# A change to a kernel

A Trainium2 kernel in raw Bass. Each change is traced through the code before it is run; then its result is given, and at the end why.

## The inputs

From the reference program:

~~~python
D_MODEL = 1024
BATCH = 1
SEQ = 256
DEPTH = 2
CHUNK = 64
N_MIXERS = 2
POOL_WINDOWS = (2, 4, 8, 16)
POOL_GROUPS = len(POOL_WINDOWS)
POOL_GW = D_MODEL // POOL_GROUPS
N_HEADS = 16
HEAD_DIM = D_MODEL // N_HEADS
LEFT_CHUNKS = 8
BAND_CHUNKS = LEFT_CHUNKS + 1
BAND = BAND_CHUNKS * CHUNK
REL_CLIP = 256
D_FF = 2816
CONV_W = 3
N_A = (DEPTH + 1) // 2
N_B = DEPTH // 2
EPS = 1e-6
DEPTH_2 = 1
RET_HEADS = 8
RET_DK = 64
RET_DV = 128
RET_CHUNK = 128
ROPE_BASE = 10000.0
SB_HEADS = 8
SB_DH = 64
SB_BLOCK = 128
PEER_HEADS = 8
N_KEYS = 128
N_EXPERTS = N_KEYS * N_KEYS
PEER_TOPK = 16
PEER_DKEY = 256
PEER_CHUNK = 128
RET_QK = RET_HEADS * RET_DK
RET_V = RET_HEADS * RET_DV
SB_W = SB_HEADS * SB_DH
IN_SIZES = (RET_QK, RET_QK, RET_V, RET_V, SB_W, SB_W, SB_W, D_MODEL, D_MODEL)
IN_WIDTH = sum(IN_SIZES)
_drawn_inputs = setup_inputs
def setup_inputs(seed=0):
    out = dict(first_inputs(seed))
    for name, value in second_inputs(seed + 1).items():
        if name != "x":
            out[name + "_2"] = value
    return out
def setup_inputs(seed=0):
    import zlib
    import numpy as np
    out = dict(_drawn_inputs(seed))
    spreads = {}
    factors = {'attn_q_norm': 8.0,
     'attn_k_norm': 8.0,
     'attn_rel_bias': 3.495,
     'ffn_conv_b': 3.16,
     'norm_attn_2': 3.824,
     'ret_q_norm_2': 7.126,
     'ret_k_norm_2': 7.228,
     'ret_group_norm_2': 20.917,
     'sb_q_norm_2': 32.76,
     'sb_k_norm_2': 30.467,
     'norm_ffn_2': 28.128}
    for name, (base, spread) in spreads.items():
        noise = np.random.default_rng([zlib.crc32(name.encode()), seed]).standard_normal(out[name].shape)
        drawn = base * np.exp(spread * noise) if base else spread * noise
        out[name] = __import__('jax').numpy.asarray(drawn.astype(out[name].dtype))
    for name, factor in factors.items():
        out[name] = (out[name] * factor).astype(out[name].dtype)
    return out
~~~

## The kernel

This version passes the check below. Parts that the changes do not touch are left out, as marked.

~~~python
import math
from contextlib import ExitStack
import numpy as np
import concourse.bass as bass
from concourse import mybir
F = mybir.dt.float32
R = mybir.dt.float32r
U32 = mybir.dt.uint32
B16 = mybir.dt.bfloat16
ALU = mybir.AluOpType
ACT = mybir.ActivationFunctionType
AX = mybir.AxisListType.X
T = 256
D = 1024
KD = D // 128
FF = 2816
JF = FF // 128
EPS = 1e-6
# ... lines 19 to 71 left out
ORDER = _order()
N_BLOCKS = len(ORDER)
AT = {name: b for b, name in enumerate(ORDER)}
ENTRY = [0, AT["gate0", 0], AT["qk", 0], AT["gate1", 0], AT["sqk", 0], AT["pq", 0]]
GAIN = ["mix_norm0", "ffn_norm0", "mix_norm1", "ffn_norm1", "norm_attn_2", "norm_ffn_2"]
SECOND = [b + 1 for b in ENTRY[1:]]
ATT, MIX, PQ, UP, WP = AT["qk", 0], AT["sqk", 0], AT["pq", 0], AT["u", 0], AT["w", 0]
NQUAD = T // 4
ROUTED = 42
# ... lines 81 to 88 stand in the diff
for _b in range(N_BLOCKS):
# ... lines 90 to 96 stand in the diff
    _made[high_on_pool(_b)] += 1
    HIGH.append((high_on_pool(_b), _made[high_on_pool(_b)]))
# ... lines 99 to 115 stand in the diff
    return 4 * meets_before(c)
# ... lines 117 to 124 left out
SPANS = ((0, 128), (128, 384))
TURN_SLOT = {27: 0, 42: 1}
def build(nc, wall, par, con, xt, rel, keys, out):
    ctx = ExitStack()
    with ctx:
        def sb(name, shape, dt=F, where=None):
            return (where or ctx).enter_context(nc.sbuf_tensor(name, shape, dt))
        def sem(name):
            return ctx.enter_context(nc.semaphore(name))
# ... lines 134 to 138 left out
        NHALF, ONEC = sb("NHALF", [128, 2, 8]), sb("ONEC", [128, 1])
        RN = sb("RN", [128, T])
        SM = [sb(f"SM{i}", [128, 2]) for i in range(3)]
        bank = [ctx.enter_context(nc.psum_tensor(f"ps{i}", [128, 512], F)) for i in range(8)]
# ... lines 143 to 146 left out
        def acc(m, first=0):
# ... lines 148 to 154 left out
        NR = [sb(f"NR{i}", [128, 8, 2, 8], F, early) for i in range(3)]
# ... lines 156 to 161 left out
            FH, FL = sb("FH", [128, 3, T], R, ph), sb("FL", [128, 3, T], R, ph)
        with ExitStack() as ph:
            B = sb("B", [128, 16, 384], F, ph)
            Q, K = sb("Q", [128, KD, T], F, ph), sb("K", [128, KD, T], F, ph)
            VN = sb("VN", [128, 2, D], F, ph)
            SS, PT = sb("SS", [128, 16, 384], F, ph), sb("PT", [128, 16, 384], F, ph)
            MX, NM, SE, RC = (sb(n, [128, 32], F, ph) for n in ("MX", "NM", "SE", "RC"))
            with ExitStack() as sub:
                ANAT, ASQ = (sb(n, [128, 2, 2, 512], F, sub) for n in ("ANAT", "ASQ"))
            AH, AL = sb("AH", [128, KD, T], R, ph), sb("AL", [128, KD, T], R, ph)
        with ExitStack() as ph:
# ... lines 173 to 177 left out
            DEC = sb("DEC", [128, 8, 384], F, ph)
# ... lines 179 to 181 left out
            SBH, SBL = sb("SBH", [128, 4, T], R, ph), sb("SBL", [128, 4, T], R, ph)
            ZS, LS, NS = (sb(n, [128, 2, 768], F, ph) for n in ("ZS", "LS", "NS"))
            RP = sb("RP", [128, 2, T], F, ph)
# ... lines 185 to 190 stand in the diff
        early.close()
        with ExitStack() as ph:
            IOTA = sb("IOTA", [128, 128], F, ph)[:, :]
# ... lines 194 to 234 left out
        s_const, s_bs, s_xb, s_pn, s_pm = (sem(n) for n in ("s_const", "s_bs", "s_xb", "s_pn", "s_pm"))
        s_v0, s_a1, s_v1, s_cv, s_silu, s_srn, s_v3, s_gh, s_gl = (sem(n) for n in (
            "s_v0", "s_a1", "s_v1", "s_cv", "s_silu", "s_srn", "s_v3", "s_gh", "s_gl"))
        s_ev, s_evn, s_hsum, s_hms, s_hpow, s_hinv, s_htr, s_hrt, s_hsel, s_hfin = (sem(n) for n in (
            "s_ev", "s_evn", "s_hsum", "s_hms", "s_hpow", "s_hinv", "s_htr", "s_hrt", "s_hsel", "s_hfin"))
        s_em, s_nsq, s_nq, s_nred, s_nms, s_npw, s_niv, s_nsc, s_nt, s_nev = (sem(n) for n in (
# ... lines 241 to 248 stand in the diff
        s_xin, s_xn, s_qt, s_pqk, s_scm, s_sc, s_route, s_gt, s_rtr = (sem(n) for n in (
            "s_xin", "s_xn", "s_qt", "s_pqk", "s_scm", "s_sc", "s_route", "s_gt", "s_rtr"))
        s_oh, s_pd, s_pp, s_bt, s_mm, s_mc, s_gel, s_tmg, s_xo = (sem(n) for n in (
            "s_oh", "s_pd", "s_pp", "s_bt", "s_mm", "s_mc", "s_gel", "s_tmg", "s_xo"))
        def wait_low(eng, b):
            pool_made, n = LOW[b]
            eng.wait_ge(s_lop if pool_made else s_lo, n)
        def low(eng, b):
            pool_made, n = HIGH[b]
            eng.wait_ge(s_hip if pool_made else s_hi, n)
            wh, wl = WH[:, b % NSPLIT, :], WL[:, b % NSPLIT, :]
            ins = eng.tensor_tensor(wl, RAW[:, b % NRAW, :], wh.bitcast(F), ALU.subtract)
            ins.then_inc(s_lop if LOW[b][0] else s_lo, 1)
# ... lines 262 to 299 left out
        def pool_program(pool):
            def power(r):
                pool.wait_ge(s_ms, r + 1)
                pool.tensor_tensor(SM[0][:, :], SM[1][:, :], NHALF[:, 0, 0:2], ALU.pow).then_inc(s_pw, 1)
            def group_power(g):
# ... lines 305 to 311 stand in the diff
                pool.wait_ge(s_blk, b - NSPLIT + 1)
# ... lines 313 to 319 stand in the diff
            at_b, at_s = PCOL["pool_b"], PCOL["pool_scale"]
# ... lines 321 to 325 left out
            def ffn(l):
                for j in range(JF):
                    q = JF * l + j
                    pool.wait_ge(s_silu, q + 1)
# ... lines 330 to 351 stand in the diff
                low_if_mine(b + 2)
                if high_on_pool(b + 2):
                    high(b + 2)
        def scalar_program(act):
            def high(b):
                act.wait_ge(d_raw[b % NRAW], 16 * (b // NRAW + 1))
                if b >= NSPLIT:
                    act.wait_ge(s_blk, b - NSPLIT + 1)
                act.activation(WH[:, b % NSPLIT, :], RAW[:, b % NRAW, :], ACT.Copy).then_inc(s_hi, 1)
            def enter(r):
                b0 = ENTRY[r]
# ... lines 363 to 462 left out
            def exps(m):
                act.wait_ge(s_neg, m + 1)
                for i, (lo, hi) in enumerate(SPANS):
                    for a in range(2):
                        c, h = 4 * m + 2 * i + a, 2 * m + a
                        act.activation(SS[:, h, lo:hi], SS[:, h, lo:hi], ACT.Exp, bias=NM[:, c:c + 1],
                                       accum_out=SE[:, c:c + 1]).then_inc(s_exp, 1)
            def weights_copied(m):
# ... lines 471 to 484 stand in the diff
                if n == 24:
# ... lines 486 to 522 stand in the diff
                    act.wait_ge(s_rtl, 2 * m - 2)
                act.activation(LS[:, m % 2, 0:512], bank[2][:, :], ACT.Copy).then_inc(s_uy, 1)
            def retention_centred(m):
                act.wait_ge(s_u3, m + 1)
                act.activation(LS[:, m % 2, 0:512], bank[3][:, :], ACT.Copy).then_inc(s_uc, 1)
            def retention_high(m):
                for a in range(2):
                    h = 2 * m + a
                    act.wait_ge(s_ug, h + 1)
                    act.activation(RTH[:, h, :], LS[:, m % 2, T * a:T * a + T], ACT.Copy).then_inc(s_rth, 1)
# ... lines 533 to 540 stand in the diff
                if n == 24:
# ... lines 542 to 559 stand in the diff
                        act.activation(RG[:, 4 * k:4 * k + 4, :], RG[:, 4 * k:4 * k + 4, :], ACT.Silu).then_inc(s_rgs, 1)
                if n in GATED_SLOT:
# ... lines 562 to 645 left out
        def tensor_program(pe):
            def mm(o, l, r, start, stop):
                return pe.matmul(o, l, r, start=start, stop=stop, skip_group_check=True)
# ... lines 649 to 664 left out
            def block(b, o, hi=HH, lo=HL, per_k=None, half=None, done_k=None):
                wait_low(pe, b)
                project(b, o, hi, lo, KD, 0, per_k, half, done_k).then_inc(s_blk, 1)
            def accumulate(b, hi, lo, first=False, free=None, at=0):
                wait_low(pe, b)
                wh, wl = WH[:, b % NSPLIT, :], WL[:, b % NSPLIT, :]
                for m in range(KD):
                    if free is not None and m % 2 == 0:
# ... lines 673 to 683 stand in the diff
                        ins.then_inc(s_blk, 1)
                    elif i:
                        ins.then_inc(s_acc, 1)
# ... lines 687 to 735 left out
            def ffn(l):
                base = JF * l
# ... lines 738 to 740 left out
                for j in range(1, JF):
                    if j >= 2:
                        pe.wait_ge(s_v3, base + j - 1)
                    block(AT[f"val{l}", j], bank[5 + 2 * (j % 2)][:, 0:T])
                    if j < JF - 1:
                        pe.wait_ge(s_v0, base + j)
                        block(AT[f"gate{l}", j + 1], bank[4 + 2 * ((j + 1) % 2)][:, 0:T])
# ... lines 748 to 759 stand in the diff
                    pe.wait_ge(s_nsq, 2 * g + 2)
                if g == 0:
                    pe.wait_ge(s_ms, 3)
                elif g == 4:
                    pe.wait_ge(s_rn, 3)
                for i in range(2):
                    for j in range(4):
                        ins = pe.transpose(bank[NTR_BANK[g][i]][:, c128(j)], nat[:, g % 2, j % 2, c128(2 * i + j // 2)], IDENT)
                    ins.then_inc(s_nt, 1)
# ... lines 769 to 776 left out
            def turn(m):
                pe.wait_ge(s_prob, 4 * m + 4)
                if m:
                    pe.wait_ge(s_pt, 2 * m)
                for a in range(2):
                    for i in range(3):
# ... lines 783 to 803 stand in the diff
                b = ATT + n
                if n < 16:
                    if n == 8:
                        pe.wait_ge(s_nsq, 2)
# ... lines 808 to 815 left out
                elif n < 30:
                    m = n - 24
# ... lines 818 to 829 stand in the diff
                    scores(SCO_SLOT[n])
                for m in PV_SLOT.get(n, ()):
# ... lines 832 to 834 left out
# ... lines 835 to 841 stand in the diff
                    mm(o[:, T:384], SK[r, m, 128:T], SQ[r, m, 128:T], True, True).then_inc(s_z, 1)
# ... lines 843 to 860 stand in the diff
                    ins = mm(o[r, 128:T], SV[:, 1, 64 * h:64 * h + 64], l2[:, T:384], False, True)
                ins.then_inc(s_zv, 1)
            def retention_scores(m):
                pe.wait_ge(s_nev, 16)
# ... lines 865 to 877 stand in the diff
                for a in range(2):
                    h, o, st = 2 * m + a, T * a, ZS[:, m % 2, 384 * a:384 * a + 384]
# ... lines 880 to 907 left out
            for n in range(71):
# ... lines 909 to 948 left out
                elif n < 70:
                    m = 5 if n == 69 else (n - 58) // 2
# ... lines 951 to 972 stand in the diff
                        retention_values(m)
                    elif u == 2:
# ... lines 975 to 1044 left out
        def vector_program(dve):
            def tt(o, a, b, op):
                return dve.tensor_tensor(o, a, b, op)
            def stt(o, a, s, b, op0, op1):
                return dve.scalar_tensor_tensor(out=o, in0=a, scalar=s, in1=b, op0=op0, op1=op1)
# ... lines 1050 to 1057 stand in the diff
                    tt(SQN[:, 0:2, :], SQN[:, 0:2, :], SQN[:, 2 * k:2 * k + 2, :], ALU.add).then_inc(s_sum, 1)
                dve.wait_ge(s_sum, 4 * r + 3)
                tt(SQN[:, 0, :], SQN[:, 0, :], SQN[:, 1, :], ALU.add).then_inc(s_sum, 1)
# ... lines 1061 to 1073 left out
            def enter(r):
                b0 = ENTRY[r]
# ... lines 1076 to 1079 left out
                for m in range(KD):
                    if r >= 2:
# ... lines 1082 to 1085 left out
                        tt(XT[:, m, :], XT[:, m, :], acc(m, 4 if r == 3 else 0), ALU.add).then_inc(s_x, 1)
                    elif r == 1:
                        dve.wait_ge(s_xb, m + 1)
                        dve.wait_ge(s_pm, m + 1)
                        stt(XT[:, m, :], bank[(4 + m) % 8][:, 0:T], par_col("pool_scale", m), XT[:, m, :], ALU.mult,
# ... lines 1091 to 1104 stand in the diff
                    norm_mean(0, bank[7])
                    low(dve, 1)
# ... lines 1107 to 1121 left out
            def ffn(l):
# ... lines 1123 to 1148 left out
                for j in range(1, JF - 1):
                    if j > 1:
                        low(dve, AT[f"val{l}", j] + 2)
                    conv(j)
# ... lines 1153 to 1164 stand in the diff
            def take(n, o, src):
                dve.wait_ge(s_blk, n + 1)
                tt(o, src[:, 0:T], RN[:, :], ALU.mult).then_inc(s_ev, 1)
            def group_mean(g, squares):
                dve.wait_ge(s_nsq, 2 * g + 2)
                rt, ms, y = (x[:, g] for x in NR)
                dve.tensor_reduce(y, squares[:, g % 2].rearrange("p t (h d) -> p t h d", d=64), AX, ALU.add).then_inc(s_nred, 1)
                dve.wait_ge(s_nred, g + 1)
                dve.wait_ge(s_em, 1 + g // 4)
                stt(ms, y, 1.0 / 64, EM[:, :].unsqueeze(2).to_broadcast([128, 2, 8]), ALU.mult, ALU.add).then_inc(s_nms, 1)
            def eps_of_x(r):
                dve.wait_ge(s_ms, r + 1)
# ... lines 1177 to 1191 stand in the diff
                for t_ in range(2):
                    tt(heads(nat[:, g % 2, t_, :]), heads(src[t_]), NR[0][:, g, t_, :].unsqueeze(2).to_broadcast([128, 8, 64]),
                       ALU.mult).then_inc(s_nsc, 1)
            def biased(m):
                dve.wait_ge(s_mb, 2 * (m // 2) + 2)
                for a in range(2):
                    h, o = 2 * m + a, bank[SCO_BANK[a]]
                    dve.wait_ge(s_sco, h + 1)
                    for t_, (lo, hi) in enumerate(SPANS):
                        stt(SS[:, h, lo:hi], o[:, lo:hi], NR[0][:, 2 * (h // 8), t_, h % 8:h % 8 + 1], B[:, h, lo:hi], ALU.mult,
                            ALU.add).then_inc(s_bia, 1)
            def maxima(m):
                dve.wait_ge(s_bia, 4 * m + 4)
                for i, (lo, hi) in enumerate(SPANS):
                    c = 4 * m + 2 * i
# ... lines 1207 to 1263 stand in the diff
                dve.wait_ge(s_zn, m + 1)
                n2 = N.rearrange("p (a c) -> p a c", a=2)
                tt(n2, n2, NMASK[:, :].unsqueeze(1).to_broadcast([128, 2, 384]), ALU.mult).then_inc(s_zm, 1)
                stt(Z, Z, 0.0, L, ALU.min, ALU.subtract).then_inc(s_zs, 1)
            def stick_added(m):
                dve.wait_ge(s_zs, m + 1)
# ... lines 1270 to 1276 stand in the diff
                stt(l2, l2, -1.0, NMASK[:, :].unsqueeze(1).to_broadcast([128, 2, 384]), ALU.mult,
# ... lines 1278 to 1284 stand in the diff
                    c = PCOL[name]
# ... lines 1286 to 1288 left out
            def rotated(g, t_):
# ... lines 1290 to 1301 left out
                tt(o[:, :, 0:32], c[:, :, 0:32], s[:, :, 32:64], ALU.add).then_inc(s_rr, 1)
                tt(o[:, :, 32:64], c[:, :, 32:64], s[:, :, 0:32], ALU.add).then_inc(s_rr, 1)
# ... lines 1304 to 1310 stand in the diff
                tt(y, rt, rt, ALU.mult).then_inc(s_hinv, 1)
# ... lines 1312 to 1314 left out
                dve.tensor_scalar(y, y, -0.5, 1.5, ALU.mult, ALU.add).then_inc(s_hinv, 1)
                dve.wait_ge(s_hinv, 4 * m + 3)
                tt(rt, rt, y, ALU.mult).then_inc(s_hinv, 1)
            def value_normed(m):
                dve.wait_ge(s_hsel, m + 1)
                for a in range(2):
                    o = LS[:, m % 2, T * a:T * a + T]
                    stt(o, o, par_col("group_norm", 2 * m + a), bank[3][:, T * a:T * a + T], ALU.mult, ALU.mult).then_inc(s_hfin, 1)
# ... lines 1323 to 1331 stand in the diff
                for a in range(2):
                    y = LS[:, m % 2, T * a:T * a + T]
# ... lines 1334 to 1338 left out
            for n in range(3, 71):
                if n == 4:
                    tables()
                if n == 5:
                    norm_mean(4, bank[0])
# ... lines 1344 to 1351 stand in the diff
                        i = c - 28
# ... lines 1353 to 1379 left out
                if n in (7, 10):
# ... lines 1381 to 1403 stand in the diff
                        value_mean(m)
                        value_root(m)
                    elif u == 6:
                        dve.wait_ge(s_htr, m + 1)
# ... lines 1408 to 1414 stand in the diff
            def done(ins):
# ... lines 1416 to 1679 left out
~~~

## The check

Each version is built for the chip and then run in the instruction-level simulator with its race detector on. The run must end, and the outputs must be finite and agree with the reference within bounds. A version can fail by a data race, a semaphore race, a deadlock, NaN or inf, wrong values, a read of memory that it has not written, or a refusal by the build. The simulator fills memory that was never written with NaN and refuses most reads of bytes that still belong to an earlier tile.

## Change 1, to the kernel above

~~~diff
--- before.py
+++ after.py
@@ -81,8 +81,6 @@
 QUAD = [ROUTED + 13 * i // 10 for i in range(NQUAD)]
 QUAD_AT = {c: i for i, c in enumerate(QUAD)}
 def low_on_pool(b):
-    if b in SECOND:
-        return True
     return PQ + 5 <= b < UP + ROUTED + 2
 LOW = []
 _made = [0, 0]
@@ -90,7 +88,7 @@
     _made[low_on_pool(_b)] += 1
     LOW.append((low_on_pool(_b), _made[low_on_pool(_b)]))
 def high_on_pool(b):
-    return b in SECOND or UP + ROUTED + 4 <= b < WP
+    return b in SECOND or ATT + 5 <= b < ENTRY[3] or MIX + 5 <= b < ENTRY[5] or UP + ROUTED + 4 <= b < WP
 HIGH = []
 _made = [0, 0]
 for _b in range(N_BLOCKS):
@@ -99,17 +97,17 @@
 NAT_BANK = [(4, 5), (6, 7), (4, 5), (6, 7), (4, 5), (6, 7), (6, 7), (4, 5)]
 NAT_LAST = [3, 7, 11, 15, 3, 7, 15, 19]
 NTR_BANK = [(0, 1), (2, 3), (4, 5), (6, 7), (0, 1), (2, 3), (6, 7), (4, 5)]
-SCALED = {1: 0, 3: 1, 4: 2, 5: 3, 6: 4, 7: 5}
+SCALED = {1: 0, 3: 1, 4: 2, 5: 3}
 SPREAD = {1: 0, 3: 1, 4: 2, 5: 3}
 SCO_BANK = (2, 3)
 PTR_BANK = (0, 1)
-PV_BANK = [4, 5, 4, 5, 2, 3, 2, 3]
-Z_BANK = [(2, 3), (0, 1)] * 2
-ZV_BANK = [0, 1, 2, 3]
-SCO_SLOT = {11: 0, 12: 1, 14: 2, 15: 3, 19: 4, 20: 5, 22: 6, 23: 7}
+PV_BANK = [4, 5, 2, 3]
+Z_BANK = [(0, 1), (2, 3)] * 2
+SCO_SLOT = {12: 0, 13: 1, 15: 2, 16: 3, 19: 4, 20: 5, 22: 6, 23: 7}
 PV_SLOT = {20: (0, 1), 21: (2, 3), 24: (4, 5), 26: (6,), 27: (7,)}
-STICK_SLOT = {12: 0, 13: 1, 18: 2, 19: 3}
-GATED_SLOT = {38: 0, 39: 1, 44: 2, 49: 3}
+STICK_SLOT = {12: (0, 1), 21: (2, 3)}
+RETENTION = 31
+GATED_SLOT = {42: 0, 43: 1, 48: 2, 53: 3}
 RBR_SLOT = {57: 0, 58: 1, 60: 2, 62: 3, 64: 4, 66: 5, 68: 6, 69: 7}
 EXP_SLOT = {21: 0, 38: 1}
 def tokens_before(c):
@@ -185,6 +183,7 @@
             MH, ML = sb("MH", [128, 3, T], R, ph), sb("ML", [128, 3, T], R, ph)
             MS = [[sb(f"MS{k}{i}", [128, 2, 2], F, ph) for i in range(3)] for k in range(2)]
             MT = [sb(f"MT{k}", [2, T], F, ph) for k in range(2)]
+            EQ = sb("EQ", [128, 2, 8], F, ph)
             with ExitStack() as sub:
                 MNAT, MSQ = (sb(n, [128, 2, 2, 512], F, sub) for n in ("MNAT", "MSQ"))
             RTH, RTL = sb("RTH", [128, KD, T], R, ph), sb("RTL", [128, KD, T], R, ph)
@@ -241,8 +240,8 @@
             "s_em", "s_nsq", "s_nq", "s_nred", "s_nms", "s_npw", "s_niv", "s_nsc", "s_nt", "s_nev"))
         s_mb, s_sco, s_bia, s_max, s_neg, s_exp, s_rec, s_prob, s_ptr, s_pt, s_pv, s_ah, s_al = (sem(n) for n in (
             "s_mb", "s_sco", "s_bia", "s_max", "s_neg", "s_exp", "s_rec", "s_prob", "s_ptr", "s_pt", "s_pv", "s_ah", "s_al"))
-        s_z, s_zc, s_zl, s_zn, s_zm, s_zs, s_zt, s_za, s_ze, s_zw, s_zv, s_sbh, s_sbl = (sem(n) for n in (
-            "s_z", "s_zc", "s_zl", "s_zn", "s_zm", "s_zs", "s_zt", "s_za", "s_ze", "s_zw", "s_zv", "s_sbh", "s_sbl"))
+        s_z, s_zc, s_zb, s_zx, s_zl, s_zn, s_zm, s_zs, s_zt, s_za, s_ze, s_zw, s_zv, s_sbh, s_sbl = (sem(n) for n in (
+            "s_z", "s_zc", "s_zb", "s_zx", "s_zl", "s_zn", "s_zm", "s_zs", "s_zt", "s_za", "s_ze", "s_zw", "s_zv", "s_sbh", "s_sbl"))
         s_tab, s_rc, s_rs, s_rr, s_u1, s_ud, s_u2, s_uy, s_u3, s_uc, s_uq, s_ug, s_rth, s_rtl = (sem(n) for n in (
             "s_tab", "s_rc", "s_rs", "s_rr", "s_u1", "s_ud", "s_u2", "s_uy", "s_u3", "s_uc", "s_uq", "s_ug", "s_rth", "s_rtl"))
         s_rgs, s_gas, s_gbs, s_sbm, s_rp = (sem(n) for n in ("s_rgs", "s_gas", "s_gbs", "s_sbm", "s_rp"))
@@ -305,7 +304,7 @@
                 pool.wait_ge(s_nms, g + 1)
                 pool.tensor_tensor(NR[0][:, g], NR[1][:, g], NHALF[:, :, :], ALU.pow).then_inc(s_npw, 1)
             def low_if_mine(b):
-                if low_on_pool(b) and b not in SECOND:
+                if low_on_pool(b):
                     low(pool, b)
             def high(b):
                 pool.wait_ge(d_raw[b % NRAW], 16 * (b // NRAW + 1))
@@ -313,7 +312,6 @@
                 pool.tensor_copy(WH[:, b % NSPLIT, :], RAW[:, b % NRAW, :]).then_inc(s_hip, 1)
             def second(r):
                 high(ENTRY[r] + 1)
-                low(pool, ENTRY[r] + 1)
             pool.memset(NHALF[:, :, :], -0.5).then_inc(s_const, 1)
             pool.memset(ONEC[:, :], 1.0).then_inc(s_const, 1)
             pool.wait_ge(d_par, 16)
@@ -330,22 +328,30 @@
                     pool.tensor_tensor(FS[:, j % 2, :], FS[:, j % 2, :], RN[:, :], ALU.mult).then_inc(s_srn, 1)
             ffn(0)
             second(2)
-            power(2)
-            for g in range(4):
-                group_power(g)
+            for n in range(3, 30):
+                high(ATT + n + 2)
+                if n == 5:
+                    power(2)
+                if n in (5, 8, 13, 16):
+                    group_power({5: 0, 8: 1, 13: 2, 16: 3}[n])
             second(3)
             power(3)
             ffn(1)
             second(4)
-            power(4)
-            for g in range(4, 8):
-                group_power(g)
-            for m in range(4):
-                s = m % 2
-                pool.wait_ge(s_uc, m + 1)
-                pool.tensor_tensor(NS[:, s, 0:512], LS[:, s, 0:512], LS[:, s, 0:512], ALU.mult).then_inc(s_uq, 1)
-                pool.wait_ge(s_hms, m + 1)
-                pool.tensor_tensor(MS[s][0][:, :, :], MS[s][1][:, :, :], NHALF[:, :, 0:2], ALU.pow).then_inc(s_hpow, 1)
+            for n in range(3, 70):
+                high(MIX + n + 2)
+                if n == 5:
+                    power(4)
+                if n in (5, 8, 20):
+                    group_power({5: 4, 8: 5, 20: 7}[n])
+                for m in range(4):
+                    u, s = n - RETENTION - 5 * m, m % 2
+                    if u == 3:
+                        pool.wait_ge(s_uc, m + 1)
+                        pool.tensor_tensor(NS[:, s, 0:512], LS[:, s, 0:512], LS[:, s, 0:512], ALU.mult).then_inc(s_uq, 1)
+                    elif u == 5:
+                        pool.wait_ge(s_hms, m + 1)
+                        pool.tensor_tensor(MS[s][0][:, :, :], MS[s][1][:, :, :], NHALF[:, :, 0:2], ALU.pow).then_inc(s_hpow, 1)
             second(5)
             power(5)
             for b in range(PQ + 3, WP):
@@ -471,14 +477,20 @@
                 for a in range(2):
                     act.wait_ge(s_ptr, 2 * m + a + 1)
                     act.activation(PT[:, 2 * m + a, :], bank[PTR_BANK[a]][:, 0:384], ACT.Copy).then_inc(s_pt, 1)
+            def weights(m):
+                act.wait_ge(s_rec, m + 1)
+                for i, (lo, hi) in enumerate(SPANS):
+                    for a in range(2):
+                        c, h = 4 * m + 2 * i + a, 2 * m + a
+                        act.activation(SS[:, h, lo:hi], SS[:, h, lo:hi], ACT.Copy, scale=RC[:, c:c + 1]).then_inc(s_prob, 1)
             def values_high(m):
-                act.wait_ge(s_pv, m + 1)
-                act.activation(AH[:, m, :], bank[PV_BANK[m]][:, 0:T], ACT.Copy).then_inc(s_ah, 1)
+                act.wait_ge(s_pv, 2 * (m // 2) + 2)
+                act.activation(AH[:, m, :], bank[PV_BANK[m // 2]][:, T * (m % 2):T * (m % 2) + T], ACT.Copy).then_inc(s_ah, 1)
             for n in range(3, 31):
                 if n in (4, 8, 12, 16):
                     group_squares(n // 4 - 1, ASQ)
-                if n in (7, 11, 14, 19):
-                    g = {7: 0, 11: 1, 14: 2, 19: 3}[n]
+                if n in (7, 12, 14, 19):
+                    g = {7: 0, 12: 1, 14: 2, 19: 3}[n]
                     group_taken(g, (Q, K)[g % 2][:, 4 * (g // 2):4 * (g // 2) + 4, :], ("attn_q_norm", "attn_k_norm")[g % 2])
                 if n == 20:
                     natural(VN, 0, (4, 5), ATT + 19)
@@ -486,37 +498,42 @@
                     natural(VN, 1, (6, 7), ATT + 23)
                 if n - 4 in SCO_SLOT:
                     weights_copied(SCO_SLOT[n - 4])
-                high(ATT + n + 2)
+                if not high_on_pool(ATT + n + 2):
+                    high(ATT + n + 2)
                 if n in (4, 12):
                     group_copied(n // 4 - 1)
+                for m in PV_SLOT.get(n - 1, ()):
+                    values_high(m)
+                if n - 2 in SCO_SLOT:
+                    weights(SCO_SLOT[n - 2])
                 if n - 1 in SCO_SLOT:
                     exps(SCO_SLOT[n - 1])
-                for m in PV_SLOT.get(n - 1, ()):
-                    values_high(m)
             enter(3)
             ffn(1)
             enter(4)
             def stick_copied(m):
+                if m >= 2:
+                    act.wait_ge(s_zv, m - 1)
                 for a in range(2):
                     act.wait_ge(s_z, 2 * m + a + 1)
-                    if m >= 2:
-                        act.wait_ge(s_zv, m - 1)
                     act.activation(ZS[:, m % 2, 384 * a:384 * a + 384], bank[Z_BANK[m][a]][:, 0:384], ACT.Copy,
                                    scale=0.125).then_inc(s_zc, 1)
-            def stick_softplus(m):
-                Z, L = ZS[:, m % 2, :], LS[:, m % 2, :]
+            def stick_abs(m):
                 act.wait_ge(s_zc, 2 * m + 2)
-                act.activation(L, Z, ACT.Abs).then_inc(s_zl, 1)
-                act.wait_ge(s_zl, 3 * m + 1)
-                act.activation(L, L, ACT.Exp, scale=-1.0).then_inc(s_zl, 1)
-                act.wait_ge(s_zl, 3 * m + 2)
-                act.activation(L, L, ACT.Ln, bias=ONEC[:, :]).then_inc(s_zl, 1)
+                act.activation(LS[:, m % 2, :], ZS[:, m % 2, :], ACT.Abs).then_inc(s_zb, 1)
+            def stick_softplus(two):
+                for m in two:
+                    act.wait_ge(s_zb, m + 1)
+                    act.activation(LS[:, m % 2, :], LS[:, m % 2, :], ACT.Exp, scale=-1.0).then_inc(s_zx, 1)
+                for m in two:
+                    act.wait_ge(s_zx, m + 1)
+                    act.activation(LS[:, m % 2, :], LS[:, m % 2, :], ACT.Ln, bias=ONEC[:, :]).then_inc(s_zl, 1)
             def stick_exp(m):
                 act.wait_ge(s_za, 2 * m + 2)
                 act.activation(LS[:, m % 2, :], ZS[:, m % 2, :], ACT.Exp).then_inc(s_ze, 1)
             def stick_high(m):
                 act.wait_ge(s_zv, m + 1)
-                act.activation(SBH[:, m, :], bank[ZV_BANK[m]][:, 0:T], ACT.Copy).then_inc(s_sbh, 1)
+                act.activation(SBH[:, m, :], bank[Z_BANK[m][0]][:, 0:T], ACT.Copy).then_inc(s_sbh, 1)
             def retention_copied(m):
                 act.wait_ge(s_u2, m + 1)
                 if m >= 2:
@@ -533,8 +550,8 @@
             for n in range(3, 71):
                 if n in (4, 8, 16, 20):
                     group_squares({4: 4, 8: 5, 16: 6, 20: 7}[n], MSQ)
-                if n in (8, 11, 19, 23):
-                    g = {8: 4, 11: 5, 19: 6, 23: 7}[n]
+                if n in (9, 12, 19, 23):
+                    g = {9: 4, 12: 5, 19: 6, 23: 7}[n]
                     group_taken(g, (SQ, SK, RQ, RK)[g - 4], ("sb_q_norm", "sb_k_norm", None, None)[g - 4])
                 if n == 12:
                     natural(SV, 0, (4, 5), MIX + 11)
@@ -542,18 +559,27 @@
                     natural(RV, 0, (6, 7), MIX + 23)
                 if n == 28:
                     natural(RV, 1, (4, 5), MIX + 27)
-                high(MIX + n + 2)
+                if not high_on_pool(MIX + n + 2):
+                    high(MIX + n + 2)
                 if n - 1 in STICK_SLOT:
-                    stick_copied(STICK_SLOT[n - 1])
-                    stick_softplus(STICK_SLOT[n - 1])
-                if n - 4 in STICK_SLOT:
-                    stick_exp(STICK_SLOT[n - 4])
+                    for m in STICK_SLOT[n - 1]:
+                        stick_copied(m)
+                    for m in STICK_SLOT[n - 1]:
+                        stick_abs(m)
+                if n - 2 in STICK_SLOT:
+                    stick_softplus(STICK_SLOT[n - 2])
                 if n - 6 in STICK_SLOT:
-                    stick_high(STICK_SLOT[n - 6])
-                if n >= 29 and (n - 29) % 5 == 0 and n <= 44:
-                    retention_copied((n - 29) // 5)
-                if n >= 30 and (n - 30) % 5 == 0 and n <= 45:
-                    retention_centred((n - 30) // 5)
+                    for m in STICK_SLOT[n - 6]:
+                        stick_exp(m)
+                if n - 9 in STICK_SLOT:
+                    for m in STICK_SLOT[n - 9]:
+                        stick_high(m)
+                for m in range(4):
+                    u = n - RETENTION - 5 * m
+                    if u == 2:
+                        retention_copied(m)
+                    elif u == 3:
+                        retention_centred(m)
                 if n == 36:
                     act.wait_ge(s_ev, 8)
                     for k in range(2):
@@ -673,11 +699,14 @@
                         free(m // 2)
                     ins = mm3(acc(m, at), wh[:, c128(m)], wl[:, c128(m)], hi, lo, first and m % 2 == 0, False)
                 ins.then_inc(s_blk, 1)
-            def accumulate_last(b, ops, first=0):
+            def accumulate_last(b, ops, made, first=0):
                 wait_low(pe, b)
-                wait_low(pe, b + 1)
+                pe.wait_ge(*made[0])
                 for i, m0, n in ((0, 0, 4), (1, 0, 2), (0, 4, 2), (1, 2, 2), (0, 6, 2), (1, 4, 2), (1, 6, 2)):
                     s = (b + i) % NSPLIT
+                    if i and m0 == 0:
+                        wait_low(pe, b + 1)
+                        pe.wait_ge(*made[1])
                     for m in range(m0, m0 + n):
                         ins = mm3(acc(m, first), WH[:, s, c128(m)], WL[:, s, c128(m)], *ops[i], False, i == 1)
                     if m == 7:
@@ -748,12 +777,14 @@
                     if j < JF - 2:
                         out_block(j - 1)
                 out_block(JF - 3)
-                pe.wait_ge(s_gl, base + JF)
-                accumulate_last(AT[f"out{l}", JF - 2],
-                                [(FH[:, j % 3, :], FL[:, j % 3, :]) for j in (JF - 2, JF - 1)])
+                accumulate_last(AT[f"out{l}", JF - 2], [(FH[:, j % 3, :], FL[:, j % 3, :]) for j in (JF - 2, JF - 1)],
+                                [(s_gl, base + j + 1) for j in (JF - 2, JF - 1)])
             ffn(0)
             def group_turned(g, nat):
-                if g % 2 or g >= 4:
+                if g >= 6:
+                    pe.wait_ge(s_rr, 4 * (g - 6) + 4)
+                    pe.wait_ge(s_nsq, 2 * g + 2)
+                elif g in SCALED:
                     pe.wait_ge(s_nsc, 2 * SCALED[g] + 2)
                 else:
                     pe.wait_ge(s_nq, g + 2)
@@ -783,21 +814,19 @@
                         ins = pe.transpose(bank[PTR_BANK[a]][:, c128(i)], SS[:, 2 * m + a, c128(i)], IDENT)
                     ins.then_inc(s_ptr, 1)
             def values(m):
-                o = bank[PV_BANK[m]]
+                o, c = bank[PV_BANK[m // 2]], T * (m % 2)
                 pe.wait_ge(s_pt, 2 * m + 2)
                 pe.wait_ge(s_evn, 2 if m < 4 else 4)
-                if m in (4, 5):
+                if m >= 4:
                     pe.wait_ge(s_bia, 32)
-                elif m >= 2:
-                    pe.wait_ge(s_al, m - 1)
                 for a in range(2):
                     h, r = 2 * m + a, head_rows(a)
-                    mm(o[r, 0:T], VN[:, 0, 64 * h:64 * h + 64], PT[:, h, 0:T], True, False)
-                    ins = mm(o[r, 128:T], VN[:, 1, 64 * h:64 * h + 64], PT[:, h, T:384], False, True)
+                    mm(o[r, c:c + T], VN[:, 0, 64 * h:64 * h + 64], PT[:, h, 0:T], True, False)
+                    ins = mm(o[r, c + 128:c + T], VN[:, 1, 64 * h:64 * h + 64], PT[:, h, T:384], False, True)
                 ins.then_inc(s_pv, 1)
             def free_for_wo(k):
                 if k < 2:
-                    pe.wait_ge(s_al, k + 3)
+                    pe.wait_ge(s_al, 2 * k + 2)
                 else:
                     pe.wait_ge(s_evn, 4)
             for n in range(31):
@@ -818,12 +847,11 @@
                     pe.wait_ge(s_al, m + 1)
                     accumulate(b, AH[:, m, :], AL[:, m, :], m == 0, free_for_wo if m == 0 else None, 4)
                 else:
-                    pe.wait_ge(s_al, 8)
-                    accumulate_last(b, [(AH[:, m, :], AL[:, m, :]) for m in (6, 7)], 4)
+                    accumulate_last(b, [(AH[:, m, :], AL[:, m, :]) for m in (6, 7)], [(s_al, 7), (s_al, 8)], 4)
                 if n == 4:
                     norm_sum(2, bank[0])
-                if n in (6, 10, 13, 18):
-                    group_turned({6: 0, 10: 1, 13: 2, 18: 3}[n], ANAT)
+                if n in (6, 11, 13, 18):
+                    group_turned({6: 0, 11: 1, 13: 2, 18: 3}[n], ANAT)
                 if n - 3 in SCO_SLOT:
                     turn(SCO_SLOT[n - 3])
                 if n in SCO_SLOT:
@@ -835,7 +863,7 @@
             def stick_scores(m):
                 pe.wait_ge(s_nev, 12)
                 if m >= 2:
-                    pe.wait_ge(*((s_za, 4) if m == 2 else (s_sbl, 2)))
+                    pe.wait_ge(s_sbl, m - 1)
                 for a in range(2):
                     o, r = bank[Z_BANK[m][a]], head_rows(a)
                     mm(o[:, 0:T], SK[r, m, 0:128], SQ[r, m, :], True, True)
@@ -843,18 +871,15 @@
             def stick_later(m):
                 pe.wait_ge(d_mid, 112)
                 pe.wait_ge(s_zm, m + 1)
-                if m:
-                    pe.wait_ge(s_za, 2 * m)
-                for a in range(2):
-                    o, n2 = bank[2 + a], NS[:, m % 2, 384 * a:384 * a + 384]
+                for a in range(2):
+                    o, n2 = bank[Z_BANK[m][a]], NS[:, m % 2, 384 * a:384 * a + 384]
                     mm(o[:, 0:T], TRI[:, :], n2[:, 0:T], True, False)
                     mm(o[:, 128:T], ONES[:, :], n2[:, T:384], False, False)
                     mm(o[:, T:384], TRI[:, :], n2[:, T:384], False, True).then_inc(s_zt, 1)
             def stick_values(m):
                 pe.wait_ge(s_zw, m + 1)
                 pe.wait_ge(s_evn, 6)
-                pe.wait_ge(*((s_zc, 4) if m < 2 else (s_za, 8)))
-                o = bank[ZV_BANK[m]]
+                o = bank[Z_BANK[m][0]]
                 for a in range(2):
                     h, r, l2 = 2 * m + a, head_rows(a), LS[:, m % 2, 384 * a:384 * a + 384]
                     mm(o[r, 0:T], SV[:, 0, 64 * h:64 * h + 64], l2[:, 0:T], True, False)
@@ -865,13 +890,13 @@
                 if m == 0:
                     pe.wait_ge(s_sbl, 4)
                 else:
-                    pe.wait_ge(s_ud, 2 * m)
+                    pe.wait_ge(s_ud, 4 * m)
                 for a in range(2):
                     o, r = bank[a], head_rows(a)
                     mm(o[:, 0:T], RK[r, m, 0:128], RQ[r, m, :], True, True)
                     mm(o[:, T:384], RK[r, m, 128:T], RQ[r, m, 128:T], True, True).then_inc(s_u1, 1)
             def retention_values(m):
-                pe.wait_ge(s_ud, 2 * m + 2)
+                pe.wait_ge(s_ud, 4 * m + 4)
                 pe.wait_ge(s_evn, 8 if m < 2 else 10)
                 if m:
                     pe.wait_ge(s_uy, m)
@@ -951,22 +976,23 @@
                     pe.wait_ge(s_gl, 2 * JF + m + 1)
                     accumulate(b, MH[:, m % 3, :], ML[:, m % 3, :], m == 0)
                 else:
-                    pe.wait_ge(s_gl, 2 * JF + 8)
-                    accumulate_last(b, [(MH[:, m % 3, :], ML[:, m % 3, :]) for m in (6, 7)])
+                    accumulate_last(b, [(MH[:, m % 3, :], ML[:, m % 3, :]) for m in (6, 7)],
+                                    [(s_gl, 2 * JF + 7), (s_gl, 2 * JF + 8)])
                 if n == 4:
                     norm_sum(4, bank[0])
                 if n == 5:
                     norm_spread(4, bank[1])
-                if n in (7, 10, 18, 22):
-                    group_turned({7: 4, 10: 5, 18: 6, 22: 7}[n], MNAT)
-                if n - 5 in STICK_SLOT:
-                    stick_values(STICK_SLOT[n - 5])
-                if n in STICK_SLOT:
-                    stick_scores(STICK_SLOT[n])
-                if n - 3 in STICK_SLOT:
-                    stick_later(STICK_SLOT[n - 3])
+                if n in (8, 11, 18, 22):
+                    group_turned({8: 4, 11: 5, 18: 6, 22: 7}[n], MNAT)
+                for m in STICK_SLOT.get(n, ()):
+                    stick_scores(m)
+                for s in (4, 5):
+                    if n - s in STICK_SLOT:
+                        stick_later(STICK_SLOT[n - s][s - 4])
+                for m in STICK_SLOT.get(n - 8, ()):
+                    stick_values(m)
                 for m in range(4):
-                    u = n - 27 - 5 * m
+                    u = n - RETENTION - 5 * m
                     if u == 0:
                         retention_scores(m)
                     elif u == 1:
@@ -1050,8 +1076,10 @@
             def low_if_mine(b):
                 if not low_on_pool(b):
                     low(dve, b)
-            def squares_added(r):
+            def squares_added(r, b=None):
                 for k in range(1, 4):
+                    if b and k == 2:
+                        low(dve, b)
                     dve.wait_ge(s_sq, 8 * r + 2 * k + 2)
                     if k > 1:
                         dve.wait_ge(s_sum, 4 * r + k - 1)
@@ -1091,14 +1119,15 @@
                             ALU.add).then_inc(s_x, 1)
                     if m:
                         x_low(m - 1)
-                    if r in (2, 4) and m == 5:
-                        low(dve, b0 + 2)
+                    if r in (2, 4) and m in (3, 5):
+                        low(dve, b0 + (m - 1) // 2)
                 x_low(KD - 1)
                 if r in (2, 4):
                     low(dve, b0 + 3)
-                    squares_added(r)
-                    low(dve, b0 + 4)
+                    squares_added(r, b0 + 4)
                     return
+                if r:
+                    low(dve, b0 + 1)
                 squares_added(r)
                 if r == 0:
                     low(dve, 0)
@@ -1153,12 +1182,14 @@
                     low(dve, AT[f"gate{l}", j + 1] + 2)
                     product(j)
                     gate(j + 1)
-                    low(dve, AT[f"gate{l}", j + 1] + 3)
+                    if j < JF - 2:
+                        low(dve, AT[f"gate{l}", j + 1] + 3)
                     product_low(j)
                 conv(JF - 1)
-                low(dve, AT[f"out{l}", JF - 1])
+                low(dve, AT[f"out{l}", JF - 2])
                 product(JF - 1)
                 product_low(JF - 1)
+                low(dve, AT[f"out{l}", JF - 1])
                 low(dve, AT[f"out{l}", JF - 1] + 1)
             ffn(0)
             enter(2)
@@ -1177,15 +1208,16 @@
                 dve.tensor_scalar(EM[:, :], SM[1][:, :], EPS, None, ALU.mult).then_inc(s_em, 1)
             def group_root(g, factor=1.0):
                 rt, ms, y = (x[:, g] for x in NR)
-                dve.wait_ge(s_npw, g + 1)
+                k = g - (g > 6)
+                dve.wait_ge(s_npw, k + 1)
                 tt(y, rt, rt, ALU.mult).then_inc(s_niv, 1)
-                dve.wait_ge(s_niv, 4 * g + 1)
+                dve.wait_ge(s_niv, 4 * k + 1)
                 tt(y, y, ms, ALU.mult).then_inc(s_niv, 1)
-                dve.wait_ge(s_niv, 4 * g + 2)
+                dve.wait_ge(s_niv, 4 * k + 2)
                 dve.tensor_scalar(y, y, -0.5 * factor, 1.5 * factor, ALU.mult, ALU.add).then_inc(s_niv, 1)
-                dve.wait_ge(s_niv, 4 * g + 3)
+                dve.wait_ge(s_niv, 4 * k + 3)
                 tt(rt, rt, y, ALU.mult).then_inc(s_niv, 1)
-                dve.wait_ge(s_niv, 4 * g + 4)
+                dve.wait_ge(s_niv, 4 * k + 4)
             def heads(ap):
                 return ap.rearrange("p (h d) -> p h d", d=64)
             def group_scaled(g, nat, src):
@@ -1207,57 +1239,49 @@
                     dve.tensor_reduce(MX[:, c:c + 2], SS[:, 2 * m:2 * m + 2, lo:hi], AX, ALU.max).then_inc(s_max, 1)
                 dve.wait_ge(s_max, 2 * m + 2)
                 dve.tensor_scalar(NM[:, 4 * m:4 * m + 4], MX[:, 4 * m:4 * m + 4], -1.0, None, ALU.mult).then_inc(s_neg, 1)
-            def weights(m):
+            def reciprocals(m):
                 dve.wait_ge(s_exp, 4 * m + 4)
                 dve.reciprocal(RC[:, 4 * m:4 * m + 4], SE[:, 4 * m:4 * m + 4]).then_inc(s_rec, 1)
-                dve.wait_ge(s_rec, m + 1)
-                for i, (lo, hi) in enumerate(SPANS):
-                    for a in range(2):
-                        c, h = 4 * m + 2 * i + a, 2 * m + a
-                        dve.tensor_scalar(SS[:, h, lo:hi], SS[:, h, lo:hi], RC[:, c:c + 1], None,
-                                          ALU.mult).then_inc(s_prob, 1)
             def values_low(m):
-                dve.wait_ge(s_ah, m + 1)
-                tt(AL[:, m, :], bank[PV_BANK[m]][:, 0:T], AH[:, m, :].bitcast(F), ALU.subtract).then_inc(s_al, 1)
+                dve.wait_ge(s_ah, 2 * (m // 2) + 2)
+                tt(AL[:, m, :], bank[PV_BANK[m // 2]][:, T * (m % 2):T * (m % 2) + T], AH[:, m, :].bitcast(F), ALU.subtract).then_inc(s_al, 1)
             def natural_banks(g):
                 return [bank[i][:, :] for i in NAT_BANK[g]]
             for n in range(3, 31):
+                if n - 1 in SCO_SLOT:
+                    biased(SCO_SLOT[n - 1])
+                    maxima(SCO_SLOT[n - 1])
+                if n - 2 in SCO_SLOT:
+                    reciprocals(SCO_SLOT[n - 2])
                 if n == 5:
                     norm_mean(2, bank[0])
                     eps_of_x(2)
-                if n in (8, 16):
-                    group_mean(n // 4 - 1, ASQ)
+                if n in (5, 8, 13, 16):
+                    group_mean({5: 0, 8: 1, 13: 2, 16: 3}[n], ASQ)
+                for m in PV_SLOT.get(n - 1, ()):
+                    values_low(m)
                 low_if_mine(ATT + n + 2)
-                if n in (5, 13):
-                    group_mean((n - 5) // 4, ASQ)
                 if n == 6:
                     norm_root(2)
                 if n in (7, 15):
                     group_root((n - 7) // 4, 0.125)
-                if n in (6, 9, 17, 20):
-                    g = {6: 0, 9: 1, 17: 2, 20: 3}[n]
+                if n in (6, 9, 18, 20):
+                    g = {6: 0, 9: 1, 18: 2, 20: 3}[n]
                     dve.wait_ge(d_rel[g], 16)
                     dve.memset(B[0:64, 4 * g:4 * g + 4, 64:128], -1e30).then_inc(s_mb, 1)
                     dve.memset(B[0:64, 4 * g:4 * g + 4, 320:384], -1e30).then_inc(s_mb, 1)
-                if n - 1 in SCO_SLOT:
-                    biased(SCO_SLOT[n - 1])
-                    maxima(SCO_SLOT[n - 1])
-                if n - 2 in SCO_SLOT:
-                    weights(SCO_SLOT[n - 2])
                 if n in (10, 17):
                     g = 1 if n == 10 else 3
                     group_root(g)
                     if g == 3:
                         dve.wait_ge(s_nt, 4)
                     group_scaled(g, ANAT, natural_banks(g))
-                for m in PV_SLOT.get(n - 1, ()):
-                    values_low(m)
             enter(3)
             ffn(1)
             enter(4)
             def stick_terms(m):
                 Z, L, N = ZS[:, m % 2, :], LS[:, m % 2, :], NS[:, m % 2, :]
-                dve.wait_ge(s_zl, 3 * m + 3)
+                dve.wait_ge(s_zl, m + 1)
                 if m >= 2:
                     dve.wait_ge(s_zv, m - 1)
                 stt(N, Z, 0.0, L, ALU.max, ALU.add).then_inc(s_zn, 1)
@@ -1270,7 +1294,7 @@
                 for a in range(2):
                     z = ZS[:, m % 2, 384 * a:384 * a + 384]
                     dve.wait_ge(s_zt, 2 * m + a + 1)
-                    tt(z, z, bank[2 + a][:, 0:384], ALU.add).then_inc(s_za, 1)
+                    tt(z, z, bank[Z_BANK[m][a]][:, 0:384], ALU.add).then_inc(s_za, 1)
             def stick_weights(m):
                 l2 = LS[:, m % 2, :].rearrange("p (a c) -> p a c", a=2)
                 dve.wait_ge(s_ze, m + 1)
@@ -1278,7 +1302,7 @@
                     ALU.mult).then_inc(s_zw, 1)
             def stick_low(m):
                 dve.wait_ge(s_sbh, m + 1)
-                tt(SBL[:, m, :], bank[ZV_BANK[m]][:, 0:T], SBH[:, m, :].bitcast(F), ALU.subtract).then_inc(s_sbl, 1)
+                tt(SBL[:, m, :], bank[Z_BANK[m][0]][:, 0:T], SBH[:, m, :].bitcast(F), ALU.subtract).then_inc(s_sbl, 1)
             def tables():
                 dve.wait_ge(d_mid, 112)
                 for i, name in enumerate(("ret_q_norm", "ret_k_norm")):
@@ -1304,7 +1328,7 @@
             def value_mean(m):
                 dve.wait_ge(s_hsum, m + 1)
                 sums = bank[7][:, 0:4].rearrange("p (k c) -> p k c", k=2)
-                dve.tensor_scalar(MS[m % 2][1][:, :, :], sums, 1.0 / 128, EPS, ALU.mult, ALU.add).then_inc(s_hms, 1)
+                stt(MS[m % 2][1][:, :, :], sums, 1.0 / 128, EQ[:, :, 2 * m:2 * m + 2], ALU.mult, ALU.add).then_inc(s_hms, 1)
             def value_root(m):
                 rt, ms, y = (x[:, :, :] for x in MS[m % 2])
                 dve.wait_ge(s_hpow, m + 1)
@@ -1323,9 +1347,11 @@
             def retention_decayed(m):
                 dve.wait_ge(d_dec[m], 16)
                 for a in range(2):
-                    dve.wait_ge(s_u1, 2 * m + a + 1)
-                    tt(ZS[:, m % 2, 384 * a:384 * a + 384], bank[a][:, 0:384], DEC[:, 2 * m + a, :],
-                       ALU.mult).then_inc(s_ud, 1)
+                    h = 2 * m + a
+                    dve.wait_ge(s_u1, h + 1)
+                    for t_, lo, hi in ((0, 0, T), (1, T, 384)):
+                        stt(ZS[:, m % 2, 384 * a + lo:384 * a + hi], bank[a][:, lo:hi], NR[0][:, 7, t_, h:h + 1],
+                            DEC[:, h, lo:hi], ALU.mult, ALU.mult).then_inc(s_ud, 1)
             def retention_gated(m):
                 dve.wait_ge(s_rgs, 2)
                 dve.wait_ge(s_hfin, 2 * m + 2)
@@ -1344,8 +1370,11 @@
                     eps_of_x(4)
                 if n in (8, 16, 20):
                     group_mean({8: 5, 16: 6, 20: 7}[n], MSQ)
-                if n - 4 in STICK_SLOT:
-                    stick_added(STICK_SLOT[n - 4])
+                if n in (16, 17, 20, 21):
+                    rotated(6 + (n >= 20), n % 4)
+                for s in (5, 6):
+                    if n - s in STICK_SLOT:
+                        stick_added(STICK_SLOT[n - s][s - 5])
                 for c in (n - 1,):
                     b = MIX + c
                     if 28 <= c < 52:
@@ -1381,23 +1410,22 @@
                     g = 4 + n // 10
                     group_root(g)
                     group_scaled(g, MNAT, natural_banks(g))
-                if n in (16, 17, 20, 21):
-                    rotated(6 + (n >= 20), n % 4)
-                if n in (18, 22):
-                    g = 6 + (n - 18) // 4
-                    group_root(g)
-                    dve.wait_ge(s_rr, 4 * (g - 6) + 4)
-                    group_scaled(g, MNAT, [MNAT[:, g % 2, t_, :] for t_ in range(2)])
-                if n - 2 in STICK_SLOT:
-                    stick_terms(STICK_SLOT[n - 2])
-                if n - 5 in STICK_SLOT:
-                    stick_weights(STICK_SLOT[n - 5])
-                if n - 6 in STICK_SLOT:
-                    stick_low(STICK_SLOT[n - 6])
-                if n in GATED_SLOT and n < 39:
+                if n == 18:
+                    dve.wait_ge(s_nms, 7)
+                    dve.tensor_scalar(EQ[:, :, :], NR[1][:, 6], EPS, None, ALU.mult).then_inc(s_em, 1)
+                if n == 23:
+                    group_root(7)
+                for s in (3, 4):
+                    if n - s in STICK_SLOT:
+                        stick_terms(STICK_SLOT[n - s][s - 3])
+                for m in STICK_SLOT.get(n - 7, ()):
+                    stick_weights(m)
+                for m in STICK_SLOT.get(n - 9, ()):
+                    stick_low(m)
+                if n in GATED_SLOT and n < 43:
                     retention_gated(GATED_SLOT[n])
                 for m in range(4):
-                    u = n - 27 - 5 * m
+                    u = n - RETENTION - 5 * m
                     if u == 1:
                         retention_decayed(m)
                     elif u == 5:
@@ -1408,7 +1436,7 @@
                         dve.tensor_copy(MT[m % 2][:, :], bank[7][0:2, T:2 * T]).then_inc(s_hrt, 1)
                     elif u == 7:
                         value_normed(m)
-                if n in GATED_SLOT and n >= 39:
+                if n in GATED_SLOT and n >= 43:
                     retention_gated(GATED_SLOT[n])
             enter(5)
             nr = 0
~~~

### Trace

1. Hunks in order.
- low_on_pool drops SECOND; high_on_pool gains ATT+5..ENTRY[3] and MIX+5..ENTRY[5]. LOW/HIGH counts change on s_lo, s_lop, s_hi, s_hip.
- Tables: SCALED loses 6, 7; PV_BANK has 4 entries; Z_BANK swapped; ZV_BANK removed; new SCO_SLOT, STICK_SLOT, RETENTION=31, GATED_SLOT.
- New EQ [128,2,8]; new semaphores s_zb, s_zx.
- Pool: high() for n in 3..29 and 3..69; group_power for 0..3, 4, 5, 7 only; retention squares at u=3, pow at u=5.
- ACT: weights() moved here (s_rec, s_prob, RC); values_high on shared banks; stick split into abs/softplus; new slots.
- PE: accumulate_last waits; group_turned; values; stick banks; s_ud counts 4m.
- DVE: low() moves; group_root k; reciprocals; values_low; value_mean with EQ; retention_decayed with NR[0][:, 7]; new slots.

2. s_npw, s_nms and the skipped group 6. Pool's printed group_power: `pool.wait_ge(s_nms, g + 1)` then `.then_inc(s_npw, 1)`. Order: g=0,1,2,3,4,5,7, so s_npw reaches 1..6, then 7 after g=7. group_root(7): k=6, `dve.wait_ge(s_npw, k + 1)` = 7, met by g=7. s_niv: six earlier roots give 24; 4k+1=25. Consistent. group_mean(6) still runs at n=16, so s_nms is 7 after g=6 and 8 after g=7; pool waits 8 for g=7. The EQ write waits `s_nms, 7`. Counts agree.

3. low() coverage. ENTRY+1 lows now on DVE: r=2,4 via `b0 + (m - 1) // 2` (m=3 gives b0+1, m=5 gives b0+2), then b0+3, then b0+4 inside squares_added at k=2; other r via `low(dve, b0 + 1)`. LOW counts need block order. In ffn the last trip j=JF-2 skips gate+3; `out JF-2` then `out JF-1`, then +1 follow. Whether gate(JF-1)+3 equals out JF-2 rests on _order(), which is left out.

4. Pool high. n=3..29 covers ATT+5..ATT+31; second(3) does ENTRY[3]+1. ACT's n=30 trip: ATT+32. The last attention trip n=30 uses accumulate_last on b, b+1 = ATT+30, ATT+31, so ENTRY[3]=ATT+32, not on pool; ACT does it. The mix range MIX+5..MIX+71 fits likewise with n=70. Pool's high waits `s_blk, b - NSPLIT + 1`; NSPLIT is left out. Does group_power(7) at pool n=20 stall the chain? It follows high(MIX+22) and needs group_mean(7) at DVE n=20, before DVE's low(MIX+22); group_squares(7) on ACT needs block 19. No cycle shows.

5. Softmax chain, m=0, slot 12: scores PE 12; biased, maxima DVE 13; exps ACT 13; reciprocals DVE 14; weights ACT 14 (waits s_rec 1); turn PE 15 waits s_prob 4. In ACT n=14, weights(0) precedes exps(1); reciprocals(0) needs only exps(0). biased(1) at DVE 14 precedes reciprocals(0) and needs scores(1) at PE 13, after block ATT+13, whose low was at DVE 11. Free. SS ordering: weights waits s_rec, which follows `s_exp, 4m+4`. RC as scale pointer in SBUF is legal. Is NR group 2 ready for m=4 (slot 19)? group_root(2) at n=15. s_mb for m=4 needs 6: memset g=2 at DVE 18, biased(4) at 20. For m=6 needs 8: g=3 at 20, biased(6) at 23. Met.

6. PV banks. values(0), (1) share bank 4 at columns 0:256 and 256:512. Each group starts and stops before the next `start=True`; the Trainium skill, "PSUM — Partial Sum Buffer", states that first_mm clears bits, not data, so m=0's result survives. values_high waits s_pv 2(m//2)+2, so both writers are done; values_low waits s_ah 2(m//2)+2, so ACT and DVE never share the bank. m=4,5 use bank 2 after `s_bia, 32`; m=6,7 bank 3. values(6) at PE 26: values_high(6) at ACT 27 waits s_pv 8, given by values(7) at PE 27 after block ATT+27 (m=3, s_al 4). values_low(4),(5) at DVE 25 need values at PE 24, which need s_pt 10, 12: weights_copied(5) at ACT 24 (slot 20), and s_bia 32: biased(7) at DVE 24. turn(5) is PE 23. No cycle. DVE 27 values_low(6) waits s_ah 8, needing values_high(7) at ACT 28, needing PE 27's block ATT+27 (low at DVE 25). Values(7) needs s_pt 16: weights_copied(7) at ACT 27, placed before values_high(6). Its turn(7) is PE 26. It runs. free_for_wo: bank 4 after s_al 2, bank 5 after s_al 4: matches the new map.

7. Stick banks, m=0 on (0,1), m=1 on (2,3). stick_scores PE 12 after s_nev 12 (group_taken(5) at ACT 12 reading banks 2,3). stick_later waits s_zm, downstream of s_zc via s_zb, s_zx, s_zl. stick_values writes bank Z[m][0] after s_zw, downstream of s_za 2m+2. stick_scores(2) at PE 21 waits s_sbl 1; stick_low(0) is at DVE 21, stick_high(0) ACT 21, stick_values(0) PE 20 needing s_zw from DVE 19. DVE 21 precedes only low(MIX+24) onward; block MIX+21 needs low from DVE 19. Runs. Bank 1 and 3 readers (stick_added) precede s_sbl on the chain. stick_copied(2) at ACT 22 waits s_zv 1 before overwriting ZS; stick_abs(2) writes LS after s_zc 6, behind that wait. retention_scores(0) at PE 31 waits s_sbl 4 (DVE 30). retention_values writes bank 2 later, after that PE wait.

8. group_turned(6): `s_rr, 4*(g-6)+4` replaces the s_nsc link, plus s_nsq 14 for banks 6,7. The rotated reads of banks 6,7 lie behind s_rr through unseen s_rc/s_rs waits. rotated(7) writes MNAT slot 1, last read by group_turned(5) at PE 11; s_nsq 16 follows block 19 on PE. rotated(6) writes slot 0, read at PE 8, likewise. Rotated's waits are left out, but it still follows group_mean in the same trip.

9. EQ. Written at DVE n=18, first read by value_mean(0) at u=5, n=36. Direct wait on s_em 3 is absent. Is the same-engine read ordered? value_mean waits s_hsum 1, a PE event downstream of s_ud, incremented by later DVE instructions. The Trainium skill, "VectorE: DVE Perf Modes", states one intervening DVE instruction removes the stale read; many intervene. s_em: group_mean waits 1+g//4 ≤ 2; the third increment follows eps_of_x(4), already waited for at g=4, so no ambiguity. stt has one PSUM input, legal. Does EQ alias MNAT? It is allocated before the `sub` stack, so no; it aliases attention-phase bytes long finished. Index: EQ[:, t, 2m+c] must match sums[k, c]; the s_hsum matmul layout is left out. A swap would affect only eps scaled by mean square; ms near 1 would give near-equal eps.

10. Retention maths. Skipping q's rstd scales each token-head output by sqrt(ms); the per-head normalisation cancels it when eps becomes EPS·ms = EQ. k's rstd goes per key partition: columns 0:256 are keys 0:128 (t=0), 256:384 keys 128:256 (t=1), matching `((0, 0, T), (1, T, 384))`. group_root(7) ends with its s_niv wait at n=23. s_ud now 4 per m; waits 4m and 4m+4 match.

11. Retention slots: m=3 u=7 at n=53, GATED_SLOT 53 runs after the loop; m=0 value_normed at 38, gated 42; m=1 normed 43, gated after it. ZS reuse by retention_decayed(0) follows s_u1 behind s_sbl 4. retention_copied(0) writes LS behind the same chain. Pool's NS write follows s_uc.

12. Weighing. No printed count, bank or shape fails. The riskiest new access is value_mean's read of EQ without its own wait, closed by `dve.wait_ge(s_hsum, m + 1)` downstream of later DVE work; unseen block order and bank reuse add residual risk of a race. The forecast is a pass.

Verdict before the run: it passes the check (chance of passing: 62 in 100).

### Result

The version passed the check. It also gave the right result on a Trainium2 chip.

## Why change 1 passed

A near version failed with a data race:

~~~text
PsumBankConflict: PSUM bank conflict (core 0): DVE READ(ps4) and the earlier Activation READ(ps4) both use PSUM bank 4, partitions 0-31, and nothing orders them: the earlier instruction is Activation instruction #265 and engine DVE is only synchronized with Activation instructions through #264.
Prior Instruction I-2459 : ACT Activation wait:S[s_pv]>=2 out=[dt.float32r@AH_set+256:[[2048, 128], [1, 256]]] in=[dt.float32@ps4_set+256:[[512, 128], [1, 256]], 0, 1, 0] func=ActivationFunctionType.Copy  update:S[s_ah]++1
[cut]
~~~

From that version to this one:

~~~diff
--- before.py
+++ after.py
@@ -1209,13 +1209,14 @@
             def group_root(g, factor=1.0):
                 rt, ms, y = (x[:, g] for x in NR)
-                dve.wait_ge(s_npw, g + 1)
+                k = g - (g > 6)
+                dve.wait_ge(s_npw, k + 1)
                 tt(y, rt, rt, ALU.mult).then_inc(s_niv, 1)
-                dve.wait_ge(s_niv, 4 * g + 1)
+                dve.wait_ge(s_niv, 4 * k + 1)
                 tt(y, y, ms, ALU.mult).then_inc(s_niv, 1)
-                dve.wait_ge(s_niv, 4 * g + 2)
+                dve.wait_ge(s_niv, 4 * k + 2)
                 dve.tensor_scalar(y, y, -0.5 * factor, 1.5 * factor, ALU.mult, ALU.add).then_inc(s_niv, 1)
-                dve.wait_ge(s_niv, 4 * g + 3)
+                dve.wait_ge(s_niv, 4 * k + 3)
                 tt(rt, rt, y, ALU.mult).then_inc(s_niv, 1)
-                dve.wait_ge(s_niv, 4 * g + 4)
+                dve.wait_ge(s_niv, 4 * k + 4)
             def heads(ap):
                 return ap.rearrange("p (h d) -> p h d", d=64)
@@ -1243,5 +1244,5 @@
                 dve.reciprocal(RC[:, 4 * m:4 * m + 4], SE[:, 4 * m:4 * m + 4]).then_inc(s_rec, 1)
             def values_low(m):
-                dve.wait_ge(s_ah, m + 1)
+                dve.wait_ge(s_ah, 2 * (m // 2) + 2)
                 tt(AL[:, m, :], bank[PV_BANK[m // 2]][:, T * (m % 2):T * (m % 2) + T], AH[:, m, :].bitcast(F), ALU.subtract).then_inc(s_al, 1)
             def natural_banks(g):
~~~

The change packs the results of two head pairs (two values of m) into one PSUM bank: `bank[PV_BANK[m // 2]]` at column `T * (m % 2)`. Bank 4 then holds m=0 and m=1, read by ACT in values_high and by DVE in values_low. The deciding rule is in the message and in the Trainium skill, "PSUM — Partial Sum Buffer": two engines may not touch one bank and quadrant at once, even two reads of disjoint columns.

The near version kept `dve.wait_ge(s_ah, m + 1)`. Instruction I-2459 waits `s_pv>=2` and copies `ps4_set+256` to `AH_set+256`, which is values_high(1). The DVE instruction is cut from the message, but the message has DVE synchronized only through Activation #264, the instruction before #265. In ACT's order that is values_high(0), which gives s_ah 1. The DVE read is therefore values_low(0), released at s_ah 1 and unordered against ACT's read of the other half of bank 4. By the skill page the overlap can raise PSUM_COLLISION on a chip (not run).

This version waits `dve.wait_ge(s_ah, 2 * (m // 2) + 2)`: 2, 2, 4, 4, 6, 6, 8, 8 for m=0..7. Both ACT copies finish before DVE enters the bank. On the ACT side, `act.wait_ge(s_pv, 2 * (m // 2) + 2)` keeps both PE writers ahead of the reads. The other hunk, `k = g - (g > 6)` in group_root, mends a separate and later fault that the message does not report: with group 6 skipped, the printed pool code brings s_npw to 7, and the near version's group_root(7) waited for 8. Step 2 of the trace counted this correctly.

The starting kernel was safe with `m + 1` because `PV_BANK[m]` put neighbouring m in different banks and values waited `s_al, m - 1` or `s_bia, 32` before reuse.

The trace in hindsight. Step 6 decided it: it closed the shared bank with the s_pv and s_ah waits and cleared the m=6, 7 chain. Step 12 ranked the EQ read riskiest; the near run points to values_low.

Step 8 is false in "still follows group_mean in the same trip": rotated runs at n=16, 17, 20, 21, and trips 17 and 21 hold no group_mean.

Steps 3, 4, 7, 8 and 9 rested on left-out lines: _order(), NSPLIT, the place of low in the mixer loop, rotated's waits, the s_hsum layout. Step 9's "ms near 1" was a guess. The pass settles block order, freedom from deadlock and race under the check, and that the outputs with this EQ indexing stay within the check's bounds.

To carry over. When a change packs several matmul results into one PSUM bank, restate every wait per bank and quadrant: each read by the second reading engine must be ordered against all of the first engine's reads of that bank and quadrant, not only the read of its own columns.
